# A change to a kernel

A Trainium2 kernel in Tile. Each change is traced through the code before it is run; then its result is given, and at the end why.

## The inputs

From the reference program:

~~~python
D_MODEL = 2048
BATCH = 1
SEQ = 256
DEPTH = 1
ATTN_HEADS = 8
HEAD_DIM = 128
ATTN_WIDTH = ATTN_HEADS * HEAD_DIM
CONV_WIDTH = D_MODEL // 2
CONV_K = 3
MOBA_BLOCK = 256
MOBA_TOP_K = 3
QUERY_CHUNK = 64
D_FF = 4 * D_MODEL
PLE_DIM = 256
RMS_EPS = 1e-6
IN_SIZES = (ATTN_WIDTH, ATTN_WIDTH, ATTN_WIDTH, CONV_WIDTH, CONV_WIDTH, CONV_WIDTH, D_MODEL, D_MODEL)
IN_COLS = sum(IN_SIZES)
kernel_name = 'hybrid_moba_shortconv_block'
_drawn_inputs = setup_inputs
def setup_inputs(seed: int = 0) -> dict:
    key = jax.random.key(seed)
    ks = jax.random.split(key, 16)
    f32 = jnp.float32
    def nrm(k, shape, scale):
        return jax.random.normal(k, shape, f32) * scale
    def gain(k, shape):
        return 1.0 + 0.05 * jax.random.normal(k, shape, f32)
    return {
        'x': nrm(ks[0], (BATCH, SEQ, D_MODEL), 1.0),
        'p': nrm(ks[1], (DEPTH, BATCH, SEQ, PLE_DIM), 1.0),
        'g_mix': gain(ks[2], (DEPTH, D_MODEL)),
        'w_in': nrm(ks[3], (DEPTH, D_MODEL, IN_COLS), D_MODEL ** -0.5),
        'g_q': gain(ks[4], (DEPTH, HEAD_DIM)),
        'g_k': gain(ks[5], (DEPTH, HEAD_DIM)),
        'w_conv': nrm(ks[6], (DEPTH, CONV_K, CONV_WIDTH), CONV_K ** -0.5),
        'w_attn_out': nrm(ks[7], (DEPTH, ATTN_WIDTH, D_MODEL), ATTN_WIDTH ** -0.5),
        'w_conv_out': nrm(ks[8], (DEPTH, CONV_WIDTH, D_MODEL), CONV_WIDTH ** -0.5),
        'w_o': nrm(ks[9], (DEPTH, D_MODEL, D_MODEL), D_MODEL ** -0.5),
        'g_mlp': gain(ks[10], (DEPTH, D_MODEL)),
        'w_up': nrm(ks[11], (DEPTH, D_MODEL, D_FF), D_MODEL ** -0.5),
        'w_down': nrm(ks[12], (DEPTH, D_FF, D_MODEL), D_FF ** -0.5),
        'g_ple': gain(ks[13], (DEPTH, D_MODEL)),
        'w_ple_gate': nrm(ks[14], (DEPTH, D_MODEL, D_MODEL), D_MODEL ** -0.5),
        'w_ple_proj': nrm(ks[15], (DEPTH, PLE_DIM, D_MODEL), PLE_DIM ** -0.5),
    }
def setup_inputs(seed=0):
    import zlib
    import numpy as np
    out = dict(_drawn_inputs(seed))
    spreads = {}
    factors = {'g_q': 8.0, 'g_k': 8.0, 'g_ple': 23.076}
    for name, (base, spread) in spreads.items():
        noise = np.random.default_rng([zlib.crc32(name.encode()), seed]).standard_normal(out[name].shape)
        drawn = base * np.exp(spread * noise) if base else spread * noise
        out[name] = __import__('jax').numpy.asarray(drawn.astype(out[name].dtype))
    for name, factor in factors.items():
        out[name] = (out[name] * factor).astype(out[name].dtype)
    return out
~~~

## The kernel

This version passes the check below.

~~~python
from contextlib import ExitStack
import concourse.bass as bass
import concourse.tile as tile
from concourse import mybir
from concourse.masks import make_causal_mask, make_identity
from concourse._compat import with_exitstack
F32 = mybir.dt.float32
F32R = mybir.dt.float32r
AF = mybir.ActivationFunctionType
ALU = mybir.AluOpType
AX = mybir.AxisListType
PSUM = bass.MemoryType.PSUM
N_SLOT = 50
P = 128
S = 256
D = 2048
NT = S // P
HEADS = 8
HD = 128
CW = 512
KU = 4
UNIT = 2048
HALF = UNIT // 2
EPS = 1e-6
SCALE = HD ** -0.5
MASKED = -3.0e38
G_MIX, G_MLP, G_PLE, G_Q, G_K, W_CONV = 0, 16, 32, 48, 49, 50
N_VEC = W_CONV + 24
@with_exitstack
def hybrid_block_kernel(ctx: ExitStack, tc: tile.TileContext, ins: dict, out: bass.AP):
    nc = tc.nc
    const = ctx.enter_context(tc.tile_pool(name="const", bufs=1))
    wp = ctx.enter_context(tc.tile_pool(name="wp", bufs=7))
    bp = ctx.enter_context(tc.tile_pool(name="bp", bufs=N_SLOT))
    sm = ctx.enter_context(tc.tile_pool(name="sm", bufs=2))
    pp = ctx.enter_context(tc.tile_pool(name="pp", bufs=1, space=PSUM))
    dram = ctx.enter_context(tc.tile_pool(name="dram", bufs=1, space=bass.MemoryType.DRAM))
    def slot(shape, dtype, name):
        return bp.tile(shape, dtype, tag="slot", name=name)
    banks = {"acc": [0, 1, 2, 3, 4, 5], "tr": [6, 7]}
    def psum(kind, shape, name):
        i = banks[kind].pop(0)
        banks[kind].append(i)
        return pp.tile(shape, F32, tag=f"b{i}", name=name)
    def bank(name):
        return psum("acc", [P, CW], name)
    ordered = [False]
    def inorder(ins):
        return tc.keep_in_program_order(ins) if ordered[0] else ins
    def act(*args, **kw):
        return inorder(nc.scalar.activation(*args, **kw))
    def mm(*args, **kw):
        return inorder(nc.tensor.matmul(*args, **kw))
    def load(*args):
        return inorder(nc.sync.dma_start(*args))
    class vec_ops:
        def __getattr__(self, name):
            return lambda *args, **kw: inorder(getattr(nc.vector, name)(*args, **kw))
    dve = vec_ops()
    vec = const.tile([P, N_VEC], F32, name="vec")
    nc.scalar.dma_start(vec, ins["vec"])
    half = const.tile([P, 8], F32, name="half")
    dve.memset(half, -0.5)
    warm = const.tile([P, 8], F32, name="warm")
    act(warm, half, AF.Copy)
    ident = const.tile([P, P], F32, name="ident")
    make_identity(nc, ident)
    ones = const.tile([P, P], F32, name="ones")
    nc.gpsimd.memset(ones, 1.0)
    mask = const.tile([P, 3, P], F32, name="mask")
    make_causal_mask(nc, mask[:, 0, :], MASKED)
    nc.gpsimd.memset(mask[:, 1, :], 0.0)
    make_causal_mask(nc, mask[:, 2, :], MASKED)
    def col(i):
        return vec[:, i:i + 1]
    def rsqrt_mean(dst, sumsq, n, k):
        dve.tensor_scalar(dst, sumsq, 1.0 / n, EPS, op0=ALU.mult, op1=ALU.add)
        nc.gpsimd.tensor_tensor(dst, dst, half[:, :k], op=ALU.pow)
    def split(hi, lo, src, gain=None):
        if gain is None:
            act(hi, src, AF.Copy)
            dve.tensor_sub(lo, src, hi.bitcast(F32))
        else:
            act(hi, src, AF.Copy, scale=gain)
            dve.scalar_tensor_tensor(lo, src, gain, hi.bitcast(F32), op0=ALU.mult, op1=ALU.subtract)
    def xsplit(xs, k, src, gain=None):
        x = slot([P, 2, S], F32R, "x")
        split(x[:, 0, :], x[:, 1, :], src, gain)
        xs[k] = x
    pending = []
    def run_pending(n):
        for _ in range(min(n, len(pending))):
            pending.pop(0)()
    def split_half(raw, step=HALF, between=None):
        hi = wp.tile([P, HALF], F32R, tag="hi", name="w_hi")
        lo = wp.tile([P, HALF], F32R, tag="lo", name="w_lo")
        for i in range(0, HALF, step):
            if between:
                between(i // step)
            split(hi[:, i:i + step], lo[:, i:i + step], raw[:, i:i + step])
        return hi, lo
    def load_unit(w):
        raw = wp.tile([P, UNIT], F32, tag="raw", name="raw", bufs=3)
        load(raw, w)
        return [split_half(raw[:, h * HALF:(h + 1) * HALF]) for h in range(2)]
    def load_half(w):
        raw = wp.tile([P, HALF], F32, tag="raw", name="raw", bufs=3)
        load(raw, w)
        return split_half(raw)
    def load_rows(w):
        raw = wp.tile([P, UNIT], F32, tag="raw", name="raw", bufs=3)
        load(raw.rearrange("p (n f) -> p n f", n=4), w.rearrange("n p f -> p n f"))
        src = raw.rearrange("p (n k m) -> p k n m", n=4, k=KU)
        halves = []
        for h in range(2):
            hi = wp.tile([P, HALF], F32R, tag="hi", name="w_hi")
            lo = wp.tile([P, HALF], F32R, tag="lo", name="w_lo")
            view = [t.rearrange("p (k n m) -> p k n m", n=4, k=2) for t in (hi, lo)]
            for j in range(2):
                split(view[0][:, j], view[1][:, j], src[:, 2 * h + j])
            halves.append((hi, lo))
        return halves
    def rows(units, xs, name, pops=1):
        nu = len(units)
        ps = [bank(f"ps_{name}_{t}") for t in range(NT)]
        for u, unit in enumerate(units):
            wt = unit()
            for j in range(KU):
                k = KU * u + j
                hi, lo = (p[:, (j % 2) * CW:(j % 2 + 1) * CW] for p in wt[j // 2])
                for t in range(NT):
                    xh, xl = (xs[k][:, i, t * P:(t + 1) * P] for i in range(2))
                    mm(ps[t], xh, hi, start=k == 0, stop=False)
                    mm(ps[t], xh, lo, start=False, stop=False)
                    mm(ps[t], xl, hi, start=False, stop=k == KU * nu - 1)
            run_pending(pops)
        return ps
    def qkv(c, loader=load_unit):
        return [lambda u=u: loader(ins["w_qkv"][c, u]) for u in range(4)]
    def tiles(wname, n, us=range(4)):
        w = ins[wname]
        return [lambda u=u: load_rows(w[n:n + 4, :, u * CW:(u + 1) * CW]) for u in us]
    def tile_of(wt, part, i):
        return wt[i // 8][part][:, (i % 8) * P:(i % 8 + 1) * P]
    def cols(wt, xs, name, at=0, nk=16, flush=None):
        ps = bank(f"ps_{name}")
        def high(k):
            mm(ps, tile_of(wt, 0, at + k), xs[k].rearrange("p a s -> p (a s)"), start=k == 0, stop=k == nk - 1)
        for k in range(nk - 1):
            if k == flush:
                run_pending(len(pending))
            high(k)
        for k in range(nk):
            mm(ps[:, S:], tile_of(wt, 1, at + k), xs[k][:, 0, :], start=False, stop=False)
        high(nk - 1)
        return ps
    def total(dst, ps):
        act(dst, ps[:, S:], AF.Copy)
        dve.tensor_add(dst, ps[:, :S], dst)
    def temp(name):
        return sm.tile([P, S], F32, tag="temp", name=name, bufs=8)
    def square_sum(ss, i, src):
        if i == 0:
            act(ss, src, AF.Square)
        else:
            sq = sm.tile([P, 2, S], F32, tag="sq", name="sq", bufs=1)
            act(sq, src, AF.Square)
            dve.tensor_add(ss, ss, sq)
    def rstd_columns(ss, name):
        ps = psum("tr", [P, NT], f"ps_ss_{name}")
        for t in range(NT):
            for i in range(2):
                mm(ps[:, t:t + 1], ss[:, i, t * P:(t + 1) * P], ones[:, 0:1], start=i == 0, stop=i == 1)
        rstd = const.tile([P, NT], F32, name=f"rstd_{name}")
        rsqrt_mean(rstd, ps, D, NT)
        return rstd
    def rstd_rows(rstd, name):
        diag = slot([P, NT, P], F32, f"diag_{name}")
        for t in range(NT):
            dve.tensor_scalar_mul(diag[:, t, :], ident, rstd[:, t:t + 1])
        ps = psum("tr", [P, S], f"ps_rstd_{name}")
        mm(ps, ones, diag.rearrange("p t s -> p (t s)"), start=True, stop=True)
        row = const.tile([P, S], F32, name=f"rstd_row_{name}")
        act(row, ps, AF.Copy)
        return row
    xT, st0, xraw = {}, {}, {}
    ss0 = slot([P, 2, S], F32, "ss0")
    def load_first(w):
        raw = wp.tile([P, UNIT], F32, tag="raw", name="raw", bufs=3)
        at = len(xraw)
        for i in range(KU):
            load(raw[:, i * CW:(i + 1) * CW], w[:, i * CW:(i + 1) * CW])
            if i % 2 == 0:
                u = at + i // 2
                xraw[u] = slot([P, 2, S], F32, f"x_{u}")
                src = ins["xT"][u].rearrange("p (k s) -> p k s", s=S)
                if u == 0:
                    for k in range(2):
                        load(xraw[u][:, k, :], src[:, k, :])
                else:
                    load(xraw[u], src)
        def split_x(k):
            xsplit(xT, k, xraw[k // 2][:, k % 2, :], col(G_MIX + k))
        return [split_half(raw[:, h * HALF:(h + 1) * HALF], CW, lambda i: split_x(2 * (at + h) + i)) for h in range(2)]
    def x_stats():
        for u in range(8):
            pending.append(lambda u=u: square_sum(ss0, u, xraw[u]))
        pending.append(lambda: st0.update(col=rstd_columns(ss0, "mix")))
        pending.append(lambda: st0.update(row=rstd_rows(st0["col"], "mix")))
    qs, ks, vs = {}, {}, {}
    def tokens(ps, name):
        parts = []
        for t in range(NT):
            raw = slot([P, CW], F32, f"{name}_{t}")
            act(raw, ps[t], AF.Copy, scale=st0["col"][:, t:t + 1])
            parts.append(raw)
        return parts
    def qk_evac(ps, name):
        parts = tokens(ps, name)
        ssq = sm.tile([P, NT, 4], F32, tag="ssqh", name=f"ssq_{name}")
        for t in range(NT):
            junk = sm.tile([P, HD], F32, tag="junk", name="junk", bufs=1)
            for h in range(4):
                act(junk, parts[t][:, h * HD:(h + 1) * HD], AF.Square, accum_out=ssq[:, t, h:h + 1])
        rinv = sm.tile([P, NT, 4, 1], F32, tag="rinvh", name=f"rinv_{name}")
        rsqrt_mean(rinv.rearrange("p t h o -> p (t h o)"), ssq.rearrange("p t h -> p (t h)"), HD, NT * 4)
        for t in range(NT):
            heads = parts[t].rearrange("p (h d) -> p h d", d=HD)
            dve.tensor_mul(heads, heads, rinv[:, t].to_broadcast([P, 4, HD]))
        return parts
    attnT = {}
    def head(h):
        c, o = h // 4, (h % 4) * HD
        st = {}
        def qk_transpose():
            ps = psum("tr", [P, 2, S], f"tr_qk_{h}")
            for i, src in enumerate((qs[c], ks[c])):
                for t in range(NT):
                    nc.tensor.transpose(ps[:, i, t * P:(t + 1) * P], src[t][:, o:o + HD], ident)
            qk = slot([P, 2, S], F32, f"qkT_{h}")
            for i, g in enumerate((G_Q, G_K)):
                act(qk[:, i, :], ps[:, i, :], AF.Copy, scale=col(g))
            st["qk"] = qk
        def scores():
            qk = st["qk"]
            ps = psum("tr", [P, 3, P], f"ps_s_{h}")
            mm(ps[:, 0, :], qk[:, 0, :P], qk[:, 1, :P], start=True, stop=True)
            mm(ps[:, 1:3, :], qk[:, 0, P:], qk[:, 1, :], start=True, stop=True)
            s = slot([P, 3, P], F32, f"s_{h}")
            dve.scalar_tensor_tensor(s, ps, SCALE, mask, op0=ALU.mult, op1=ALU.add)
            nmax = sm.tile([P, NT], F32, tag="nmax", name=f"nmax_{h}")
            den = sm.tile([P, NT], F32, tag="den", name=f"den_{h}")
            for t, part in enumerate((s[:, 0, :], s[:, 1:3, :].rearrange("p a b -> p (a b)"))):
                dve.tensor_reduce(nmax[:, t:t + 1], part, axis=AX.X, op=ALU.max, negate=True)
                act(part, part, AF.Exp, bias=nmax[:, t:t + 1], accum_out=den[:, t:t + 1])
            dve.reciprocal(den, den)
            dve.tensor_scalar_mul(s[:, 0, :], s[:, 0, :], den[:, 0:1])
            dve.tensor_scalar_mul(s[:, 1:3, :], s[:, 1:3, :], den[:, 1:2])
            st["p"] = s
        def p_transpose():
            ps = psum("tr", [P, 3, P], f"tr_p_{h}")
            for i in range(3):
                nc.tensor.transpose(ps[:, i, :], st["p"][:, i, :], ident)
            pT = slot([P, 3, P], F32, f"pT_{h}")
            act(pT, ps, AF.Copy)
            st["pT"] = pT
        def values():
            pT = st["pT"]
            ps = psum("tr", [P, S], f"ps_o_{h}")
            mm(ps, vs[c][0][:, o:o + HD], pT[:, 0:2, :], start=True, stop=False)
            mm(ps[:, P:], vs[c][1][:, o:o + HD], pT[:, 2, :], start=False, stop=True)
            xsplit(attnT, h, ps)
        pending.extend((qk_transpose, scores, p_transpose, values))
    for c in range(2):
        if c == 0:
            ps_q = rows(qkv(0, load_first), xT, "q0")
            x_stats()
            ps_k = rows(qkv(2), xT, "k0", pops=3)
            qs[c], ks[c] = qk_evac(ps_q, "q0"), qk_evac(ps_k, "k0")
        else:
            qs[c] = qk_evac(rows(qkv(1), xT, "q1"), "q1")
            ks[c] = qk_evac(rows(qkv(3), xT, "k1"), "k1")
        vs[c] = tokens(rows(qkv(4 + c), xT, f"v{c}"), f"v{c}")
        for h in range(4 * c, 4 * c + 4):
            head(h)
    w_in = ins["w_in"]
    row0 = st0["row"]
    convT = {}
    for j in range(8):
        cc, cx, cb = temp("cc"), temp("cx"), temp("cb")
        for i, dst in ((1, cc), (2, cx), (0, cb)):
            total(dst, cols(load_unit(w_in[8 * i + j]), xT, f"conv{i}_{j}"))
            dve.tensor_mul(dst, dst, row0)
            run_pending(1)
        u = sm.tile([P, S + 2], F32, tag="u", name=f"u_{j}")
        nc.gpsimd.memset(u[:, 0:2], 0.0)
        dve.tensor_mul(u[:, 2:], cc, cx)
        y = temp("y")
        act(y, u[:, 2:], AF.Copy, scale=col(W_CONV + 16 + j))
        dve.scalar_tensor_tensor(y, u[:, 1:S + 1], col(W_CONV + 8 + j), y, op0=ALU.mult, op1=ALU.add)
        dve.scalar_tensor_tensor(y, u[:, 0:S], col(W_CONV + j), y, op0=ALU.mult, op1=ALU.add)
        dve.tensor_mul(y, y, cb)
        xsplit(convT, j, y)
    def transposed(n, src, done):
        ps = psum("tr", [P, 2, S], f"tr_{n}")
        for i in range(2):
            o = (n + i) % 4 * P
            for t in range(NT):
                nc.tensor.transpose(ps[:, i, t * P:(t + 1) * P], src[t][:, o:o + P], ident)
        done(n, ps)
    mT = {}
    def split_m(n, ps):
        for i in range(2):
            xsplit(mT, n + i, ps[:, i, :])
    for c in range(4):
        gates = []
        for i in range(2):
            ps = rows(tiles("w_in", 24 + 16 * i + 4 * c), xT, f"g{i}_{c}", pops=2)
            g = [slot([P, CW], F32, f"g{i}_{c}_{t}") for t in range(NT)]
            for t in range(NT):
                act(g[t], ps[t], AF.Sigmoid, scale=st0["col"][:, t:t + 1])
            gates.append(g)
        run_pending(len(pending))
        for i, xs in enumerate((attnT, convT)):
            ps = rows(tiles("w_branch", 4 * c, range(2 * i, 2 * i + 2)), xs, f"y{i}_{c}")
            for t in range(NT):
                dve.tensor_mul(gates[i][t], ps[t], gates[i][t])
        for t in range(NT):
            dve.tensor_add(gates[0][t], gates[0][t], gates[1][t])
        for n in (4 * c, 4 * c + 2):
            pending.append(lambda n=n, m=gates[0]: transposed(n, m, split_m))
    r = {}
    def add_to_r(n, src):
        dst = r[n // 2][:, n % 2, :]
        for i in range(2):
            dve.tensor_add(dst, src[:, i * S:(i + 1) * S], dst)
    for u in range(8):
        r[u] = slot([P, 2, S], F32, f"r_{u}")
        load(r[u], ins["xT"][u].rearrange("p (k s) -> p k s", s=S))
    hT = {}
    ss1 = slot([P, 2, S], F32, "ss1")
    r_kept = [dram.tile([P, 2, S], F32, tag=f"r{u}", name=f"r_kept_{u}") for u in range(4)]
    for n in range(16):
        add_to_r(n, cols(load_unit(ins["w_o"][n]), mT, f"o_{n}", flush=12))
        xsplit(hT, n, r[n // 2][:, n % 2, :], col(G_MLP + n))
        if n % 2 == 1:
            square_sum(ss1, n // 2, r[n // 2])
            if n // 2 < 4:
                nc.gpsimd.dma_start(r_kept[n // 2], r[n // 2])
    hP = {}
    row1 = None
    ss2 = slot([P, 2, S], F32, "ss2")
    uT, u_raw, wS, sums, wU, evac = {}, {}, {}, {}, {}, {}
    banks["acc"], banks["tr"] = [4, 5, 6], [2, 3]
    prod = {}
    units = []
    for q in range(4):
        units += [("up", i) for i in range(16 * q + (q > 0), 16 * q + 16 + (q < 3))]
        units += [("dn", (q, n)) for n in range(8, 16)]
    up_at = {i: g for g, (kind, i) in enumerate(units) if kind == "up"}
    NU = len(units)
    todo = [(j, i) for j in range(32) for i in range(3)]
    after = []
    for g in range(NU):
        some = []
        while todo and len(some) < (1 if g < 88 else 2) and up_at[2 * todo[0][0] + 1] + 3 <= g:
            some.append(todo.pop(0))
        after.append(some)
    assert not todo
    def load_raw(g):
        if g < NU:
            kind, i = units[g]
            w = ins["w_up"][i] if kind == "up" else ins["w_down"][16 * i[0] + i[1]]
            wU[g] = [wp.tile([P, UNIT], F32, tag="raw", name="raw", bufs=3)]
            load(wU[g][0], w)
    def split_unit(g, h):
        if g < NU:
            raw = wU[g][0]
            wU[g].append(split_half(raw[:, h * HALF:(h + 1) * HALF]))
    def half_tiles(name):
        return tuple(wp.tile([P, HALF], F32R, tag=t, name=f"{name}_{t}") for t in ("hi", "lo"))
    def load_pair(j):
        q, k = j // 8, 2 * (j % 8)
        raw = wp.tile([P, 4, CW], F32, tag="raw", name="raw_s", bufs=3)
        for i, (n, d) in enumerate(((0, 0), (4, 1), (4, 0), (0, 1))):
            src = ins["w_down"][16 * q + n:16 * q + n + 4, :, (k + d) * P:(k + d + 1) * P]
            load(raw[:, i, :].rearrange("p (n m) -> p n m", n=4), src.rearrange("n p m -> p n m"))
        wS[j] = {"raw": raw}
    def both(w, names, hi, lo):
        for i, name in enumerate(names):
            w[name] = hi[:, i * CW:(i + 1) * CW], lo[:, i * CW:(i + 1) * CW]
    def split_part(j, i):
        w = wS[j]
        if i == 0:
            raw = w["raw"]
            hi, lo = half_tiles("b")
            flat = raw[:, 0:2, :].rearrange("p a f -> p (a f)")
            split(hi, lo, flat)
            both(w, ("B11", "B22"), hi, lo)
            sum_u(j)
            t = wp.tile([P, 2, CW], F32, tag="t", name="t13", bufs=2)
            dve.tensor_sub(t, raw[:, 0:2, :], raw[:, 2:3, :].to_broadcast([P, 2, CW]))
            w["t13"] = t
        elif i == 1:
            raw, t = w["raw"], w["t13"]
            hi, lo = half_tiles("t13")
            split(hi, lo, t.rearrange("p a f -> p (a f)"))
            both(w, ("T1", "T3"), hi, lo)
            t2 = wp.tile([P, 2, CW], F32, tag="t", name="t24", bufs=2)
            dve.tensor_add(t2[:, 0, :], raw[:, 1, :], t[:, 0, :])
            dve.tensor_sub(t2[:, 1, :], t2[:, 0, :], raw[:, 3, :])
            hi, lo = (slot([P, CW], F32R, f"b21_{n}") for n in range(2))
            split(hi, lo, raw[:, 3, :])
            w["B21"] = hi, lo
            w["t24"] = t2
        else:
            hi, lo = half_tiles("t24")
            split(hi, lo, w["t24"].rearrange("p a f -> p (a f)"))
            both(w, ("T2", "T4"), hi, lo)
    def sum_u(j):
        a11, a12, a21, a22 = (u_raw[2 * j + k][:, t * P:(t + 1) * P] for t in range(2) for k in range(2))
        s = slot([P, 4, P], F32, "s_raw")
        dve.tensor_add(s[:, 0, :], a21, a22)
        dve.tensor_sub(s[:, 1, :], s[:, 0, :], a11)
        dve.tensor_sub(s[:, 2, :], a11, a21)
        dve.tensor_sub(s[:, 3, :], a12, s[:, 1, :])
        hi, lo = (slot([P, 4, P], F32R, f"s_{i}") for i in range(2))
        split(hi, lo, s)
        for i in range(4):
            sums[j, f"S{i + 1}"] = hi[:, i, :], lo[:, i, :]
    PRODUCTS = ((("P1", "A11", "B11"), ("P3", "S4", "B22")), (("P5", "S1", "T1"), ("P7", "S3", "T3")),
                (("P2", "A12", "B21"), ("P6", "S2", "T2"), ("P4", "A22", "T4")))
    def pair_part(j, i):
        for name, a, b in PRODUCTS[i]:
            if j == 0:
                prod[name] = pp.tile([P, CW], F32, tag=f"b{int(name[1]) - 1}", name=name)
            if a[0] == "A":
                at = slice((int(a[1]) - 1) * P, int(a[1]) * P)
                xh, xl = (uT[2 * j + int(a[2]) - 1][:, h, at] for h in range(2))
            else:
                xh, xl = sums[j, a]
            wh, wl = wS[j][b]
            mm(prod[name], xh, wh, start=j == 0, stop=False)
            mm(prod[name], xh, wl, start=False, stop=False)
            mm(prod[name], xl, wh, start=False, stop=j == 31)
    def evacuated(ps, name):
        st = slot([P, CW], F32, name)
        act(st, ps, AF.Copy)
        return st
    def up_done(k, st):
        a = temp("a")
        dve.tensor_add(a, st[:, :S], st[:, S:])
        dve.scalar_tensor_tensor(a, a, 0.0, row1, op0=ALU.max, op1=ALU.mult)
        act(a, a, AF.Square)
        u_raw[k] = a
        xsplit(uT, k, a)
    def enter_ple(u):
        square_sum(ss2, len(hP), r[u])
        for i in range(2):
            xsplit(hP, 2 * u + i, r[u][:, i, :], col(G_PLE + 2 * u + i))
    def dn_done(q, n, st):
        if q < 3:
            for i in range(2):
                nc.gpsimd.dma_start(r[n // 2][:, n % 2, :], st[:, i * S:(i + 1) * S], accum_op=ALU.add)
        else:
            add_to_r(n, st)
            if n % 2 == 1:
                enter_ple(n // 2)
    def end_r(n, ps):
        u = n // 2
        dve.tensor_add(r[u], ps, r[u])
        enter_ple(u)
    def end_products():
        p1 = evacuated(prod["P1"], "p1")
        u2, c11, u3, c12, c21, c22 = (slot([P, CW], F32, n) for n in ("u2", "c11", "u3", "c12", "c21", "c22"))
        dve.tensor_add(u2, prod["P6"], p1)
        dve.tensor_add(c11, prod["P2"], p1)
        dve.tensor_add(u3, prod["P7"], u2)
        dve.tensor_sub(c21, u3, prod["P4"])
        dve.tensor_sub(c12, u2, prod["P5"])
        dve.tensor_sub(c22, u3, prod["P5"])
        dve.tensor_add(c12, c12, prod["P3"])
        banks["acc"], banks["tr"] = [7, 1, 5], [0, 6]
        for n, m in ((0, (c11, c21)), (2, (c11, c21)), (4, (c12, c22)), (6, (c12, c22))):
            pending.append(lambda n=n, m=m: transposed(n, m, end_r))
    for g in range(2):
        load_raw(g)
        for h in range(2):
            split_unit(g, h)
    load_raw(2)
    ended = False
    for g in range(NU):
        kind, i = units[g]
        ordered[0] = g > 1
        if g == 3:
            banks["acc"] = [7]
        load_raw(g + 3)
        for j, part in after[min(g + 3, NU - 1)]:
            if part == 0 and j not in wS:
                load_pair(j)
        if kind == "up":
            ps = cols(wU[g][1:], hT, f"up_{i}")
        else:
            ps = cols(wU[g][1:], {k: uT[16 * i[0] + k] for k in range(16)}, f"dn_{i[0]}_{i[1]}")
        if g == 0:
            rstd1 = rstd_columns(ss1, "mlp")
        if g == 1:
            row1 = rstd_rows(rstd1, "mlp")
        split_unit(g + 2, 0)
        for n in range(g) if g > 1 else ():
            if n in evac:
                k, m = units[n]
                up_done(m, evac.pop(n)) if k == "up" else dn_done(*m, evac.pop(n))
        if g + 1 < NU:
            for j, part in after[g + 1]:
                split_part(j, part)
        split_unit(g + 2, 1)
        evac[g] = evacuated(ps, kind)
        if kind == "up" and i == 63:
            up_done(i, evac.pop(g))
        for j, part in after[g]:
            pair_part(j, part)
        if not ended and prod and all(not a for a in after[g + 1:]):
            ended = True
            end_products()
            for u in range(4):
                r[u] = slot([P, 2, S], F32, f"r_{u}")
                nc.gpsimd.dma_start(r[u], r_kept[u])
        run_pending(1)
    ordered[0] = False
    dn_done(3, 15, evac.pop(NU - 1))
    run_pending(len(pending))
    banks["acc"], banks["tr"] = [1, 2, 3, 4, 5, 7], [0, 6]
    praw = slot([P, 2, S], F32, "p")
    load(praw, ins["pT"].rearrange("p (k s) -> p k s", s=S))
    pT = {}
    for k in range(2):
        xsplit(pT, k, praw[:, k, :])
    def finish(n, gate, proj):
        y = temp(f"o_{n}")
        total(y, gate)
        dve.tensor_mul(y, y, row2)
        act(y, y, AF.Sigmoid)
        if n < 15:
            z = temp(f"proj_{n}")
            total(z, proj)
        else:
            z = proj[:, :S]
        dve.tensor_mul(y, z, y)
        dve.tensor_add(y, y, r[n // 2][:, n % 2, :])
        load(out[n * P:(n + 1) * P, :], y)
    ready = []
    for n in range(16):
        wt = load_unit(ins["w_ple_gate"][n])
        if n % 4 == 0:
            wproj = load_half(ins["w_ple_proj"][n // 4])
        gate = cols(wt, hP, f"pg_{n}", flush=12)
        if n < 15:
            proj = cols([wproj], pT, f"proj_{n}", at=2 * (n % 4), nk=2)
        else:
            proj = bank("ps_proj_15")
            for k in range(2):
                wh, wl = (p[:, (6 + k) * P:(7 + k) * P] for p in wproj)
                xh, xl = (pT[k][:, i, :] for i in range(2))
                mm(proj[:, :S], wh, xh, start=k == 0, stop=False)
                mm(proj[:, :S], wh, xl, start=False, stop=False)
                mm(proj[:, :S], wl, xh, start=False, stop=k == 1)
        ready.append((n, gate, proj))
        if n == 0:
            rstd2 = rstd_columns(ss2, "ple")
            continue
        if n == 1:
            row2 = rstd_rows(rstd2, "ple")
        for args in ready:
            finish(*args)
        ready = []
def _chunks(w):
    import numpy as _np
    k, n = w.shape
    w = w.reshape(k // (KU * P), KU, P, n // CW, CW).transpose(3, 0, 2, 1, 4)
    return _np.ascontiguousarray(w).reshape(n // CW, k // (KU * P), P, UNIT)
def _tiles(w):
    import numpy as _np
    k, n = w.shape
    w = w.reshape(k // D, 16, P, n // P, P).transpose(0, 3, 2, 1, 4)
    return _np.ascontiguousarray(w).reshape(-1, P, UNIT)
def kernel(**inputs):
    import numpy as _np
    import concourse.bacc as _bacc
    from concourse.bass_utils import run_bass_kernel_spmd as _run
    a = {k: _np.asarray(v) for k, v in inputs.items()}
    def pairs(v):
        t = v.T.reshape(-1, 2, P, S).transpose(0, 2, 1, 3)
        return _np.ascontiguousarray(t).reshape(-1, P, 2 * S)
    lay = {"xT": pairs(a["x"][0]), "pT": pairs(a["p"][0, 0])[0]}
    rows = [a[k][0].reshape(-1, P) for k in ("g_mix", "g_mlp", "g_ple", "g_q", "g_k", "w_conv")]
    lay["vec"] = _np.ascontiguousarray(_np.concatenate(rows, axis=0).T)
    w_in = a["w_in"][0]
    lay["w_qkv"] = _chunks(w_in[:, :3 * HEADS * HD])
    lay["w_in"] = _tiles(w_in[:, 3 * HEADS * HD:])
    lay["w_branch"] = _tiles(_np.concatenate([a["w_attn_out"][0], a["w_conv_out"][0]], axis=0))
    for k in ("w_o", "w_up", "w_down", "w_ple_gate"):
        lay[k] = _tiles(a[k][0])
    w = a["w_ple_proj"][0].reshape(2, P, 4, 4, P).transpose(2, 1, 3, 0, 4)
    lay["w_ple_proj"] = _np.ascontiguousarray(w).reshape(4, P, HALF)
    nc = _bacc.Bacc("TRN2", target_bir_lowering=False, num_devices=1)
    ins = {
        k: nc.dram_tensor(f"in_{k}_dram", v.shape, mybir.dt.from_np(v.dtype), kind="ExternalInput").ap()
        for k, v in lay.items()
    }
    out = nc.dram_tensor("out_dram", (D, S), F32, kind="ExternalOutput").ap()
    with tile.TileContext(nc) as tc:
        hybrid_block_kernel(tc, ins, out)
    r = _run(nc, [{f"in_{k}_dram": v for k, v in lay.items()}], core_ids=[0])
    return _np.ascontiguousarray(r.results[0]["out_dram"].T).reshape(1, S, D)
~~~

## The check

Each version is built for the chip and then run in the instruction-level simulator with its race detector on. The run must end, and the outputs must be finite and agree with the reference within bounds. A version can fail by a data race, a semaphore race, a deadlock, NaN or inf, wrong values, a read of memory that it has not written, or a refusal by the build. The simulator fills memory that was never written with NaN and refuses most reads of bytes that still belong to an earlier tile. Tile gives a tile its slot at its first write; tiles of one tag take their slots in the order in which the code first writes them, while other ready work may be reordered; a deadlock over slots is found when the kernel is built.

## Change 1, to the kernel above

~~~diff
--- before.py
+++ after.py
@@ -10,7 +10,7 @@
 ALU = mybir.AluOpType
 AX = mybir.AxisListType
 PSUM = bass.MemoryType.PSUM
-N_SLOT = 50
+N_SLOT = 46
 P = 128
 S = 256
 D = 2048
@@ -76,6 +76,10 @@
     def rsqrt_mean(dst, sumsq, n, k):
         dve.tensor_scalar(dst, sumsq, 1.0 / n, EPS, op0=ALU.mult, op1=ALU.add)
         nc.gpsimd.tensor_tensor(dst, dst, half[:, :k], op=ALU.pow)
+    def high(hi, src):
+        act(hi, src, AF.Copy)
+    def low(lo, src, hi):
+        dve.tensor_sub(lo, src, hi.bitcast(F32))
     def split(hi, lo, src, gain=None):
         if gain is None:
             act(hi, src, AF.Copy)
@@ -83,8 +87,8 @@
         else:
             act(hi, src, AF.Copy, scale=gain)
             dve.scalar_tensor_tensor(lo, src, gain, hi.bitcast(F32), op0=ALU.mult, op1=ALU.subtract)
-    def xsplit(xs, k, src, gain=None):
-        x = slot([P, 2, S], F32R, "x")
+    def xsplit(xs, k, src, gain=None, room=None):
+        x = slot([P, 2, S], F32R, "x") if room is None else room
         split(x[:, 0, :], x[:, 1, :], src, gain)
         xs[k] = x
     pending = []
@@ -100,15 +104,15 @@
             split(hi[:, i:i + step], lo[:, i:i + step], raw[:, i:i + step])
         return hi, lo
     def load_unit(w):
-        raw = wp.tile([P, UNIT], F32, tag="raw", name="raw", bufs=3)
+        raw = wp.tile([P, UNIT], F32, tag="raw", name="raw", bufs=4)
         load(raw, w)
         return [split_half(raw[:, h * HALF:(h + 1) * HALF]) for h in range(2)]
     def load_half(w):
-        raw = wp.tile([P, HALF], F32, tag="raw", name="raw", bufs=3)
+        raw = wp.tile([P, HALF], F32, tag="raw", name="raw", bufs=4)
         load(raw, w)
         return split_half(raw)
     def load_rows(w):
-        raw = wp.tile([P, UNIT], F32, tag="raw", name="raw", bufs=3)
+        raw = wp.tile([P, UNIT], F32, tag="raw", name="raw", bufs=4)
         load(raw.rearrange("p (n f) -> p n f", n=4), w.rearrange("n p f -> p n f"))
         src = raw.rearrange("p (n k m) -> p k n m", n=4, k=KU)
         halves = []
@@ -186,7 +190,7 @@
     xT, st0, xraw = {}, {}, {}
     ss0 = slot([P, 2, S], F32, "ss0")
     def load_first(w):
-        raw = wp.tile([P, UNIT], F32, tag="raw", name="raw", bufs=3)
+        raw = wp.tile([P, UNIT], F32, tag="raw", name="raw", bufs=4)
         at = len(xraw)
         for i in range(KU):
             load(raw[:, i * CW:(i + 1) * CW], w[:, i * CW:(i + 1) * CW])
@@ -310,8 +314,9 @@
         done(n, ps)
     mT = {}
     def split_m(n, ps):
+        room = wp.tile([P, 2, 2, S], F32R, tag="t", name="x_m", bufs=2) if n < 4 else None
         for i in range(2):
-            xsplit(mT, n + i, ps[:, i, :])
+            xsplit(mT, n + i, ps[:, i, :], room=None if room is None else room[:, i])
     for c in range(4):
         gates = []
         for i in range(2):
@@ -339,14 +344,13 @@
         load(r[u], ins["xT"][u].rearrange("p (k s) -> p k s", s=S))
     hT = {}
     ss1 = slot([P, 2, S], F32, "ss1")
-    r_kept = [dram.tile([P, 2, S], F32, tag=f"r{u}", name=f"r_kept_{u}") for u in range(4)]
+    r_kept = [dram.tile([P, 2, S], F32, tag=f"r{u}", name=f"r_kept_{u}") for u in range(8)]
     for n in range(16):
         add_to_r(n, cols(load_unit(ins["w_o"][n]), mT, f"o_{n}", flush=12))
         xsplit(hT, n, r[n // 2][:, n % 2, :], col(G_MLP + n))
         if n % 2 == 1:
             square_sum(ss1, n // 2, r[n // 2])
-            if n // 2 < 4:
-                nc.gpsimd.dma_start(r_kept[n // 2], r[n // 2])
+            nc.gpsimd.dma_start(r_kept[n // 2], r[n // 2])
     hP = {}
     row1 = None
     ss2 = slot([P, 2, S], F32, "ss2")
@@ -359,64 +363,40 @@
         units += [("dn", (q, n)) for n in range(8, 16)]
     up_at = {i: g for g, (kind, i) in enumerate(units) if kind == "up"}
     NU = len(units)
-    todo = [(j, i) for j in range(32) for i in range(3)]
-    after = []
-    for g in range(NU):
+    todo = [(j, x) for j in range(32) for x in range(4)]
+    staged = []
+    for g in range(NU + 1):
+        kind = units[min(g, NU - 1)][0]
+        quota = (2 if g >= 72 and g % 2 == 0 else 1) if kind == "up" else 3 if g >= 88 or g % 4 == 0 else 2
         some = []
-        while todo and len(some) < (1 if g < 88 else 2) and up_at[2 * todo[0][0] + 1] + 3 <= g:
+        while todo and len(some) < quota and up_at[2 * todo[0][0] + 1] + 3 <= g:
             some.append(todo.pop(0))
-        after.append(some)
+        staged.append(some)
     assert not todo
+    def stages(g):
+        return staged[g] if 0 <= g < len(staged) else ()
     def load_raw(g):
         if g < NU:
             kind, i = units[g]
             w = ins["w_up"][i] if kind == "up" else ins["w_down"][16 * i[0] + i[1]]
-            wU[g] = [wp.tile([P, UNIT], F32, tag="raw", name="raw", bufs=3)]
+            wU[g] = [wp.tile([P, UNIT], F32, tag="raw", name="raw", bufs=4)]
             load(wU[g][0], w)
-    def split_unit(g, h):
-        if g < NU:
-            raw = wU[g][0]
-            wU[g].append(split_half(raw[:, h * HALF:(h + 1) * HALF]))
     def half_tiles(name):
         return tuple(wp.tile([P, HALF], F32R, tag=t, name=f"{name}_{t}") for t in ("hi", "lo"))
+    def unit_half(g, h):
+        if g >= NU:
+            return (lambda: None,) * 2
+        raw = wU[g][0][:, h * HALF:(h + 1) * HALF]
+        hi, lo = half_tiles("w")
+        wU[g].append((hi, lo))
+        return lambda: high(hi, raw), lambda: low(lo, raw, hi)
     def load_pair(j):
         q, k = j // 8, 2 * (j % 8)
-        raw = wp.tile([P, 4, CW], F32, tag="raw", name="raw_s", bufs=3)
+        raw = wp.tile([P, 4, CW], F32, tag="raw", name="raw_s", bufs=4)
         for i, (n, d) in enumerate(((0, 0), (4, 1), (4, 0), (0, 1))):
             src = ins["w_down"][16 * q + n:16 * q + n + 4, :, (k + d) * P:(k + d + 1) * P]
             load(raw[:, i, :].rearrange("p (n m) -> p n m", n=4), src.rearrange("n p m -> p n m"))
         wS[j] = {"raw": raw}
-    def both(w, names, hi, lo):
-        for i, name in enumerate(names):
-            w[name] = hi[:, i * CW:(i + 1) * CW], lo[:, i * CW:(i + 1) * CW]
-    def split_part(j, i):
-        w = wS[j]
-        if i == 0:
-            raw = w["raw"]
-            hi, lo = half_tiles("b")
-            flat = raw[:, 0:2, :].rearrange("p a f -> p (a f)")
-            split(hi, lo, flat)
-            both(w, ("B11", "B22"), hi, lo)
-            sum_u(j)
-            t = wp.tile([P, 2, CW], F32, tag="t", name="t13", bufs=2)
-            dve.tensor_sub(t, raw[:, 0:2, :], raw[:, 2:3, :].to_broadcast([P, 2, CW]))
-            w["t13"] = t
-        elif i == 1:
-            raw, t = w["raw"], w["t13"]
-            hi, lo = half_tiles("t13")
-            split(hi, lo, t.rearrange("p a f -> p (a f)"))
-            both(w, ("T1", "T3"), hi, lo)
-            t2 = wp.tile([P, 2, CW], F32, tag="t", name="t24", bufs=2)
-            dve.tensor_add(t2[:, 0, :], raw[:, 1, :], t[:, 0, :])
-            dve.tensor_sub(t2[:, 1, :], t2[:, 0, :], raw[:, 3, :])
-            hi, lo = (slot([P, CW], F32R, f"b21_{n}") for n in range(2))
-            split(hi, lo, raw[:, 3, :])
-            w["B21"] = hi, lo
-            w["t24"] = t2
-        else:
-            hi, lo = half_tiles("t24")
-            split(hi, lo, w["t24"].rearrange("p a f -> p (a f)"))
-            both(w, ("T2", "T4"), hi, lo)
     def sum_u(j):
         a11, a12, a21, a22 = (u_raw[2 * j + k][:, t * P:(t + 1) * P] for t in range(2) for k in range(2))
         s = slot([P, 4, P], F32, "s_raw")
@@ -424,21 +404,58 @@
         dve.tensor_sub(s[:, 1, :], s[:, 0, :], a11)
         dve.tensor_sub(s[:, 2, :], a11, a21)
         dve.tensor_sub(s[:, 3, :], a12, s[:, 1, :])
-        hi, lo = (slot([P, 4, P], F32R, f"s_{i}") for i in range(2))
-        split(hi, lo, s)
-        for i in range(4):
-            sums[j, f"S{i + 1}"] = hi[:, i, :], lo[:, i, :]
+        sums[j] = s
+    def keep(w, names, hi, lo):
+        for i, name in enumerate(names):
+            w[name] = hi[:, i * CW:(i + 1) * CW], lo[:, i * CW:(i + 1) * CW]
+    def stage(j, x):
+        w = wS[j]
+        def pieces(hi, lo, src):
+            return [(True, lambda: high(hi, src)), (False, lambda: low(lo, src, hi))]
+        if x == 0:
+            if j not in sums:
+                sum_u(j)
+            hi, lo = half_tiles("b")
+            keep(w, ("B11", "B22"), hi, lo)
+            s = sums.pop(j)
+            sh, sl = (slot([P, 4, P], F32R, f"s_{i}") for i in range(2))
+            for i in range(4):
+                w[f"S{i + 1}"] = sh[:, i, :], sl[:, i, :]
+            return pieces(hi, lo, w["raw"][:, 0:2, :].rearrange("p a f -> p (a f)")) + pieces(sh, sl, s)
+        if x == 1:
+            raw = w["raw"]
+            t = w["t13"] = wp.tile([P, 2, CW], F32, tag="t", name="t13", bufs=2)
+            hi, lo = half_tiles("t13")
+            keep(w, ("T1", "T3"), hi, lo)
+            first = [(False, lambda: dve.tensor_sub(t, raw[:, 0:2, :], raw[:, 2:3, :].to_broadcast([P, 2, CW])))]
+            return first + pieces(hi, lo, t.rearrange("p a f -> p (a f)"))
+        if x == 2:
+            raw, t13 = w["raw"], w["t13"]
+            t = w["t24"] = wp.tile([P, 2, CW], F32, tag="t", name="t24", bufs=2)
+            hi, lo = (slot([P, CW], F32R, f"b21_{n}") for n in range(2))
+            w["B21"] = hi, lo
+            part = pieces(hi, lo, raw[:, 3, :])
+            return part[:1] + [
+                (False, lambda: dve.tensor_add(t[:, 0, :], raw[:, 1, :], t13[:, 0, :])),
+                (False, lambda: dve.tensor_sub(t[:, 1, :], t[:, 0, :], raw[:, 3, :])),
+            ] + part[1:]
+        hi, lo = half_tiles("t24")
+        keep(w, ("T2", "T4"), hi, lo)
+        part = pieces(hi, lo, w["t24"].rearrange("p a f -> p (a f)"))
+        if j + 1 < 32 and 2 * j + 3 in u_raw:
+            part.insert(1, (False, lambda: sum_u(j + 1)))
+        return part
     PRODUCTS = ((("P1", "A11", "B11"), ("P3", "S4", "B22")), (("P5", "S1", "T1"), ("P7", "S3", "T3")),
-                (("P2", "A12", "B21"), ("P6", "S2", "T2"), ("P4", "A22", "T4")))
-    def pair_part(j, i):
-        for name, a, b in PRODUCTS[i]:
+                (("P2", "A12", "B21"),), (("P6", "S2", "T2"), ("P4", "A22", "T4")))
+    def products(j, x):
+        for name, a, b in PRODUCTS[x]:
             if j == 0:
                 prod[name] = pp.tile([P, CW], F32, tag=f"b{int(name[1]) - 1}", name=name)
             if a[0] == "A":
                 at = slice((int(a[1]) - 1) * P, int(a[1]) * P)
                 xh, xl = (uT[2 * j + int(a[2]) - 1][:, h, at] for h in range(2))
             else:
-                xh, xl = sums[j, a]
+                xh, xl = wS[j][a]
             wh, wl = wS[j][b]
             mm(prod[name], xh, wh, start=j == 0, stop=False)
             mm(prod[name], xh, wl, start=False, stop=False)
@@ -447,13 +464,16 @@
         st = slot([P, CW], F32, name)
         act(st, ps, AF.Copy)
         return st
-    def up_done(k, st):
-        a = temp("a")
+    def up_sum(k, st):
+        a = u_raw[k] = temp("a")
         dve.tensor_add(a, st[:, :S], st[:, S:])
         dve.scalar_tensor_tensor(a, a, 0.0, row1, op0=ALU.max, op1=ALU.mult)
-        act(a, a, AF.Square)
-        u_raw[k] = a
-        xsplit(uT, k, a)
+    def up_high(k):
+        act(u_raw[k], u_raw[k], AF.Square)
+        uT[k] = slot([P, 2, S], F32R, "x")
+        high(uT[k][:, 0, :], u_raw[k])
+    def up_low(k):
+        low(uT[k][:, 1, :], u_raw[k], uT[k][:, 0, :])
     def enter_ple(u):
         square_sum(ss2, len(hP), r[u])
         for i in range(2):
@@ -461,7 +481,7 @@
     def dn_done(q, n, st):
         if q < 3:
             for i in range(2):
-                nc.gpsimd.dma_start(r[n // 2][:, n % 2, :], st[:, i * S:(i + 1) * S], accum_op=ALU.add)
+                nc.gpsimd.dma_start(r_kept[n // 2][:, n % 2, :], st[:, i * S:(i + 1) * S], accum_op=ALU.add)
         else:
             add_to_r(n, st)
             if n % 2 == 1:
@@ -486,7 +506,8 @@
     for g in range(2):
         load_raw(g)
         for h in range(2):
-            split_unit(g, h)
+            for work in unit_half(g, h):
+                work()
     load_raw(2)
     ended = False
     for g in range(NU):
@@ -495,37 +516,49 @@
         if g == 3:
             banks["acc"] = [7]
         load_raw(g + 3)
-        for j, part in after[min(g + 3, NU - 1)]:
-            if part == 0 and j not in wS:
+        for j, x in stages(g + 2):
+            if x == 0:
                 load_pair(j)
-        if kind == "up":
-            ps = cols(wU[g][1:], hT, f"up_{i}")
-        else:
-            ps = cols(wU[g][1:], {k: uT[16 * i[0] + k] for k in range(16)}, f"dn_{i[0]}_{i[1]}")
+        if g == 85:
+            for u in range(8):
+                r[u] = slot([P, 2, S], F32, f"r_{u}")
+                nc.gpsimd.dma_start(r[u], r_kept[u])
+        xs = hT if kind == "up" else {k: uT[16 * i[0] + k] for k in range(16)}
+        ps = cols(wU[g][1:], xs, f"{kind}_{g}")
         if g == 0:
             rstd1 = rstd_columns(ss1, "mlp")
         if g == 1:
             row1 = rstd_rows(rstd1, "mlp")
-        split_unit(g + 2, 0)
-        for n in range(g) if g > 1 else ():
-            if n in evac:
-                k, m = units[n]
-                up_done(m, evac.pop(n)) if k == "up" else dn_done(*m, evac.pop(n))
-        if g + 1 < NU:
-            for j, part in after[g + 1]:
-                split_part(j, part)
-        split_unit(g + 2, 1)
+        done = [n for n in range(g) if n in evac] if g > 1 else []
+        ups = [units[n][1] for n in done if units[n][0] == "up"]
+        on_act, on_dve = unit_half(g + 2, 0)
+        on_act()
+        for n in done:
+            if units[n][0] == "up":
+                up_sum(units[n][1], evac.pop(n))
+        on_dve()
+        for k in ups:
+            up_high(k)
+        for k in ups:
+            up_low(k)
+        for n in done:
+            if units[n][0] == "dn":
+                dn_done(*units[n][1], evac.pop(n))
+        for j, x in stages(g):
+            for _, work in stage(j, x):
+                work()
+        for work in unit_half(g + 2, 1):
+            work()
         evac[g] = evacuated(ps, kind)
         if kind == "up" and i == 63:
-            up_done(i, evac.pop(g))
-        for j, part in after[g]:
-            pair_part(j, part)
-        if not ended and prod and all(not a for a in after[g + 1:]):
+            up_sum(i, evac.pop(g))
+            up_high(i)
+            up_low(i)
+        for j, x in stages(g - 1):
+            products(j, x)
+        if not ended and prod and not any(staged[g:]):
             ended = True
             end_products()
-            for u in range(4):
-                r[u] = slot([P, 2, S], F32, f"r_{u}")
-                nc.gpsimd.dma_start(r[u], r_kept[u])
         run_pending(1)
     ordered[0] = False
     dn_done(3, 15, evac.pop(NU - 1))
~~~

### Trace

1. The diff, in order.
 - `N_SLOT` 50 to 46: tag "slot", 2 KiB per partition each.
 - New `high` and `low` helpers; `xsplit` takes `room`.
 - Tag "raw" goes from 3 to 4 buffers of 8 KiB.
 - `split_m` puts mT[0..3] into tag "t" (2 buffers of 4 KiB).
 - `r_kept` has 8 DRAM tiles; every `r[u]` is saved there.
 - `after` becomes `staged`: four stages per pair, new quotas.
 - `split_part` becomes `stage`; `sum_u` moves partly to stage 3; `products` has four parts.
 - `up_done` is split into `up_sum`, `up_high`, `up_low`.
 - `dn_done` accumulates into `r_kept`; r is reloaded at g == 85.
 - The main loop is reordered; products run one unit after their stage.
 - Tag "temp" (`bufs=8`) is not altered.

2. Space. Slots lose 4 × 2 KiB = 8192 bytes, raw gains 1 × 8192 bytes. The net is zero. `room` is [P, 2, 2, S] of 4-byte elements, 4096 bytes, the same as a "t" tile. This closes.

3. `room`. Are the mT tiles complete? `split_m` runs for n = 0 and 2 with a room, and `room[:, i]` is [P, 2, S]; both halves are written by `split` before `mT` is read by `cols`. The two "t" buffers go free with the last w_o matmul, before the first `t13`. This closes.

4. Units. Up 0–16 are g 0–16, dn 17–24; up 17–32 are g 25–40, dn 41–48; up 33–48 are g 49–64, dn 65–72; up 49–63 are g 73–87, dn 88–95. NU = 96.

5. `staged`. Gate: `up_at[2 * todo[0][0] + 1] + 3 <= g`, so j = 0 may start at g = 4. In an up unit below 72 the quota is 1. Hence j0 takes g 4, 5, 6, 7; j1 takes 8–11; j2 takes 12–15; j3 stage 0 is at 16. In the dn units 17–24 the quotas are 2, 2, 2, 3, 2, 2, 2, 3, eighteen in all, reaching j7 stage 2. The last trip: g 91 takes j30.3, j31.0, j31.1, and g 92 takes j31.2 and j31.3. `assert not todo` holds. Products of stage 92 run at g = 93, and `not any(staged[93:])` then fires `end_products` after them. This closes.

6. Tag "raw". Does a fifth buffer become necessary for ever? At g = 18: raw(20), raw(21), raw_s 4 and raw_s 5, four. At g = 89: raw(91), raw(92) and raw_s 29, 30, 31, five. The load of raw_s 31 then waits on stage 29.2, the last reader of raw_s 29, which does not need raw_s 31. It blocks only the sync queue. No cycle here.

7. Tags "hi" and "lo" (7 each). At g = 20 the stages are 4.3, 5.0, 5.1, three pairs. Wanted together: unit 21 two, unit 22 two, stages three: seven. Older ones go free by `cols(20)` and `products` of stage 19, both on PE and needing nothing from unit 20's splits. This closes exactly at the limit.

8. Tag "slot". At g = 86: hT 16, r 8, uT 48–61 14, the S pair of j27 2, its B21 2, `s_raw` 1, the S pair of j28 2: 45. The evacuation of unit 86 takes the 46th. At most 46, with no need of a later writer. At g = 20: 33 for hT and uT plus about 10. This closes.

9. `r_kept`. Is an accumulate lost? The last q = 2 unit is g 72, its `dn_done` is in iteration 73, and the reload stands at 85 on the same DRAM tiles, whose accesses are tracked. The Trainium skill's DMA page says an accumulate next to another access needs the earlier DMA's semaphore; Tile supplies it for tracked tiles. `add_to_r` on the new r starts at g 89. This closes.

10. Tag "temp" next: `u_raw[k] = temp("a")`. Each lives until `sum_u(k // 2)` reads it, since `a11, a12, a21, a22` come from `u_raw`. Where does `sum_u` run? For j = 0 in stage 0, g = 4. For later j in stage 3 of j − 1, if `2 * j + 3 in u_raw`: j1 at g = 7, j2 at g = 11, j3 at g = 15. Two temps go free per four units, while up units write one per unit.

11. Run by hand. Iteration 2 writes k = 0 and 1; iteration g then writes k = g − 1.
 - g 4: write 3; live 0–3; `sum_u(0)` frees 0, 1.
 - g 7: write 6; live 2–6; `sum_u(1)` frees 2, 3.
 - g 11: write 10; live 4–10, seven; `sum_u(2)` frees 4, 5, leaving 6–10.
 - g 12: write 11, six live. g 13: write 12, seven. g 14: write 13; live 6–13, eight: the tag is full.
 - g 15: `up_sum(14)` wants a ninth.

12. Can one of the eight go free before that write? Tiles 6 and 7 are last read by `sum_u(3)`, inserted by `part.insert(1, ...)` in stage (2, 3) of iteration 15. The loop runs `up_sum(units[n][1], evac.pop(n))` before `for j, x in stages(g)`. The other tiles (8–13) are freed by still later `sum_u` calls. No other temp is held then; the conv temps ended earlier.

13. Could the scheduler put `sum_u(3)` ahead? `ordered[0] = g > 1`, so every `dve` call goes through `tc.keep_in_program_order`. The first write of a(14) is `dve.tensor_add(a, st[:, :S], st[:, S:])`, on VectorE; the four `sum_u` operations are on VectorE too and later. So the add waits for a slot that only a VectorE instruction behind it can release. That is a cycle.

14. Does the old schedule meet it? There `sum_u(j)` ran in part 0 with three parts per pair: `sum_u(4)` at g = 15, with 8–14 live, seven. So the eight buffers were enough, and the count of step 11 does not conflict with the passing code; the fourth stage per pair is what makes the lag grow.

15. Weighing. Raw, hi/lo, slots, DRAM accumulates and `end_products` close. The "temp" tag needs nine tiles at iteration 15 with eight buffers, and the release stands behind the blocked write on the same ordered engine. This holds on every schedule, and the build finds slot cycles. The forecast is a deadlock at build, before any value is computed.

Verdict before the run: it deadlocks (chance of passing: 4 in 100).

### Result

The version deadlocked.

~~~text
DeadlockException: Deadlock detected!
Tile a_6467 (needed by I-6468, InstTensorTensor from kernel.py::58) is waiting for a slot of tag 'temp' of pool 'sm' (bufs=8); all of that tag's slots are held by a_5936, a_6001, a_6069, a_6138, a_6203, a_6267, a_6333, a_6402.
Tile raw_s_6495 (needed by I-6496, InstDMACopy from kernel.py::55) is waiting for a slot of tag 'raw' of pool 'wp' (bufs=4); all of that tag's slots are held by raw_6359, raw_6429, raw_6493, raw_s_6361.
Tile ps_up_16_6500 (needed by I-6501, InstMatmult from kernel.py::53) is waiting for a slot of tag 'b7' of pool 'pp' (bufs=1); all of that tag's slots are held by ps_up_15_6431.
If the tiles on a line above must be live at the same time, raise bufs= for their tag or give some of them another tag.
  line 645, in kernel: with tile.TileContext(nc) as tc:
~~~

## Trying a fix

Steps 11 to 13 found this: `a_6467` is the ninth "temp" tile of iteration 15, and its eight holders are u_raw 6 to 13. The "raw" and 'b7' lines follow from it. A repair must supply a ninth buffer and its 1024 bytes; tag "u", used only by the convolution, can give them.

~~~diff
--- before.py
+++ after.py
@@ -163,5 +163,5 @@
         dve.tensor_add(dst, ps[:, :S], dst)
     def temp(name):
-        return sm.tile([P, S], F32, tag="temp", name=name, bufs=8)
+        return sm.tile([P, S], F32, tag="temp", name=name, bufs=9)
     def square_sum(ss, i, src):
         if i == 0:
@@ -297,5 +297,5 @@
             dve.tensor_mul(dst, dst, row0)
             run_pending(1)
-        u = sm.tile([P, S + 2], F32, tag="u", name=f"u_{j}")
+        u = sm.tile([P, S + 2], F32, tag="u", name=f"u_{j}", bufs=1)
         nc.gpsimd.memset(u[:, 0:2], 0.0)
         dve.tensor_mul(u[:, 2:], cc, cx)
~~~

Nine covers the peaks: u_raw 6 to 14 at g 15 and 8 to 16 at g 17, with the same pattern after units 25 and 49; the last group needs six. Dropping one "u" buffer frees at least 1032 bytes against 1024 added. Each `u` is read before the next one's memset, so one buffer cannot cycle. The risk is a later fault: slots reach 46 at g 86, and hi/lo reach seven, but earlier work releases both. Chance of passing: 83 in 100.

The patched version passed the check.

The run confirms that nine "temp" buffers close the cycle and that this version fits SBUF with one "u" buffer; the two edits were not run apart, and the patched version was not run on a chip. The patch cures the fault for the check and leaves the four stages in place. It gives up overlap in the convolution: the next `u` waits until the last read of the one before. That a repair must supply a ninth buffer was too strong: `sum_u` calls placed ahead of `up_sum` in each trip where the count reaches nine would also keep it within eight, but such a version was not run.

## Why change 1 failed

The rule comes from the code and the message: a slot must not wait for a release placed behind its own first write in one kept order. Before the change, part 0 of each pair called `sum_u`, three up units apart, which kept the live count within eight. The recounted peak is now nine, at g = 15, 17, 39, 41, 63 and 65, so one more buffer is enough.

On a chip. The build stops while the instructions are being ordered, so no program exists and nothing reaches a chip.

The trace in hindsight. Steps 11 to 13 decided it and hold: the tag is full after g = 14, the ninth tile is asked for at g = 15, and the release stands behind it on VectorE. One clause of step 7 is false as written: `cols(20)` does need unit 20's splits, which iteration 18 makes; what it does not need is the splits made in iteration 20, which are those of unit 22 and of the stages.

The `raw` line of the message likely concerns a load of iteration 16, which step 6 did not sample. The patched version keeps 46 slots, four raw buffers and seven hi/lo buffers, so its pass in the simulator supports what steps 6 to 8 conclude.

To carry over. When a change slows or moves the last read of tiles that a loop keeps writing, count live tiles per trip against `bufs`, at the moment of the write and before that trip's own release. Where one kept order holds both the write and the release, a release later in the same trip does not help.
